# A change to a kernel

A Trainium2 kernel in raw Bass. Each change is traced through the code before it is run; then its result is given, and at the end why.

## The inputs

From the reference program:

~~~python
D_MODEL = 1024
BATCH = 1
SEQ = 512
DEPTH = 1
CHUNK = 64
HEAD_DIM = 64
SWA_Q_HEADS = 8
SWA_KV_HEADS = 2
SWA_WINDOW = 128
WINDOW_CHUNKS = SWA_WINDOW // CHUNK
SWA_BLOCK = 128
FOX_HEADS = 4
SB_HEADS = 4
ATTN_BLOCK = 128
MIX_HEADS = SWA_Q_HEADS + FOX_HEADS + SB_HEADS
MIX_WIDTH = MIX_HEADS * HEAD_DIM
A_Q = SWA_Q_HEADS * HEAD_DIM
A_KV = SWA_KV_HEADS * HEAD_DIM
B_W = FOX_HEADS * HEAD_DIM
C_W = SB_HEADS * HEAD_DIM
IN_SPLITS = (A_Q, A_KV, A_KV, B_W, B_W, B_W, FOX_HEADS, C_W, C_W, C_W)
IN_WIDTH = A_Q + 2 * A_KV + 3 * B_W + FOX_HEADS + 3 * C_W
N_EXPERTS = 32
TOP_K = 4
D_EXPERT = D_MODEL
SWIGLU_LIMIT = 7.0
SWIGLU_ALPHA = 1.702
EXPERT_BLOCK = 256
EPS = 1e-5
kernel_name = "hybrid_chunk_causal_swa_fox_stickbreak_moe"
_drawn_inputs = setup_inputs
def setup_inputs(seed: int = 0) -> dict:
    key = jax.random.key(seed)
    ks = jax.random.split(key, 20)
    nrm = lambda k, shape, s: jax.random.normal(k, shape, jnp.float32) * s
    d = D_MODEL
    return {
        "x": nrm(ks[0], (BATCH, SEQ, d), 1.0),
        "c": nrm(ks[1], (BATCH, d), 1.0),
        "norm1_gain": 1.0 + nrm(ks[2], (DEPTH, d), 0.05),
        "norm2_gain": 1.0 + nrm(ks[3], (DEPTH, d), 0.05),
        "ada_w": nrm(ks[4], (DEPTH, d, 6 * d), 0.5 * d ** -0.5),
        "ada_b": nrm(ks[5], (DEPTH, 6 * d), 0.02),
        "w_in": nrm(ks[6], (DEPTH, d, IN_WIDTH), d ** -0.5),
        "attn_sinks": nrm(ks[7], (DEPTH, SWA_Q_HEADS), 1.0),
        "forget_bias": 1.0 + nrm(ks[8], (DEPTH, FOX_HEADS), 0.5),
        "mix_out_gain": 1.0 + nrm(ks[9], (DEPTH, MIX_WIDTH), 0.05),
        "w_out": nrm(ks[10], (DEPTH, MIX_WIDTH, d), MIX_WIDTH ** -0.5),
        "router_w": nrm(ks[11], (DEPTH, d, N_EXPERTS), d ** -0.5),
        "router_b": nrm(ks[12], (DEPTH, N_EXPERTS), 0.01),
        "expert_w_gate_up": nrm(ks[13], (DEPTH, N_EXPERTS, d, 2 * D_EXPERT), d ** -0.5),
        "expert_b_gate_up": nrm(ks[14], (DEPTH, N_EXPERTS, 2 * D_EXPERT), 0.02),
        "expert_w_down": nrm(ks[15], (DEPTH, N_EXPERTS, D_EXPERT, d), D_EXPERT ** -0.5),
        "expert_b_down": nrm(ks[16], (DEPTH, N_EXPERTS, d), 0.02),
        "final_gain": 1.0 + nrm(ks[17], (d,), 0.05),
    }
def setup_inputs(seed=0):
    import zlib
    import numpy as np
    out = dict(_drawn_inputs(seed))
    spreads = {}
    factors = {'attn_sinks': 64.0,
     'mix_out_gain': 2.738,
     'router_b': 12.698,
     'expert_b_gate_up': 8.0,
     'expert_b_down': 21.518}
    for name, (base, spread) in spreads.items():
        noise = np.random.default_rng([zlib.crc32(name.encode()), seed]).standard_normal(out[name].shape)
        drawn = base * np.exp(spread * noise) if base else spread * noise
        out[name] = __import__('jax').numpy.asarray(drawn.astype(out[name].dtype))
    for name, factor in factors.items():
        out[name] = (out[name] * factor).astype(out[name].dtype)
    return out
~~~

## The kernel

This version passes the check below. Parts that the changes do not touch are left out, as marked.

~~~python
from contextlib import ExitStack
import concourse.bass as bass
from concourse import mybir
F32 = mybir.dt.float32
F32R = mybir.dt.float32r
I32 = mybir.dt.int32
U32 = mybir.dt.uint32
ALU = mybir.AluOpType
ACT = mybir.ActivationFunctionType
AX = mybir.AxisListType
P = 128
SEQ, D = 512, 1024
NT, NK = SEQ // P, D // P
HD = 64
CW = 512
SWA_Q, SWA_KV, FOX, SB = 8, 2, 4, 4
HEADS = SWA_Q + FOX + SB
NE, TOPK = 32, 4
MAX_PASSES = NE + (SEQ * TOPK - NE) // P
NP_TAB = MAX_PASSES + 1
AB = 3
LIMIT, ALPHA, EPS = 7.0, 1.702, 1e-5
NEG = -1e30
QSCALE = HD ** -0.5
SLOTS = 6
# ... lines 26 to 29 left out
UPC = NK // KQ
# ... lines 31 to 35 left out
C_QA, C_KA, C_VA = 0, 512, 640
C_QF, C_KF, C_VF, C_FL = 768, 1024, 1280, 1536
C_QS, C_KS, C_VS = 1540, 1796, 2052
KB = 1024
def build_program(nc, x, c, norm1_gain, norm2_gain, ada_w, ada_b, w_in, attn_sinks, forget_bias,
                  mix_out_gain, w_out, router_w, router_b, w_gu, b_gu, w_dn, b_dn, final_gain, out):
    ctx = ExitStack()
    with ctx:
        base = (nc.sbuf_base + 31) // 32 * 32
        def at(name, shape, dt, offset):
            return nc.alloc_sbuf_tensor_at(name, shape, dt, offset=base + offset)
        ring = at("ring", [P, SLOTS, NK, CW], F32, 0)
# ... lines 48 to 56 left out
        ones = small("ones", [P, P], F32)
# ... lines 58 to 77 left out
        R1, R2, R3, R4 = R0 + 16 * KB, R0 + 32 * KB, R0 + 48 * KB, R0 + 86 * KB
        x_in = at("x_in", [P, NT, D], F32, R0)
        o = at("o", [P, NT, D], F32, R0)
        h2_row = at("h2_row", [P, NT, D], F32, R0)
        mod1 = at("mod1", [P, 2 * D], F32, R1)
# ... lines 83 to 88 stand in the diff
        h2T = at("h2T", [P, NK, SEQ], F32, R2)
        qaT = at("qaT", [P, 4, SEQ], F32, R3)
        kaT = at("kaT", [P, SEQ], F32, R3 + 8 * KB)
        qfT = at("qfT", [P, 2, SEQ], F32, R3 + 10 * KB)
        kfT = at("kfT", [P, 2, SEQ], F32, R3 + 14 * KB)
# ... lines 94 to 97 left out
        vf = at("vf", [P, NT, 4 * HD], F32, R3 + 29 * KB + 512)
        vs = at("vs", [P, NT, 4 * HD], F32, R3 + 33 * KB + 512)
        mod2 = at("mod2", [P, 4 * D], F32, R3)
        resid = at("resid", [P, NT, D], F32, R3 + 16 * KB)
# ... lines 102 to 113 stand in the diff
        causal_add = at("causal_add", [P, P], F32, R4 + 19 * KB)
        tail = R4 + 20 * KB
        flog = at("flog", [P, NT, FOX], F32, tail)
        fwork = at("fwork", [P, NT, FOX], F32, tail + 64)
        fbias = at("fbias", [P, FOX], F32, tail + 128)
        cumf_col = at("cumf_col", [P, NT, FOX], F32, tail + 160)
# ... lines 120 to 123 left out
        lfox = at("lfox", [P, NT, FOX], F32, tail2 + 256)
        mtmp = at("mtmp", [P, 4], F32, tail2 + 320)
        c_col = at("c_col", [P, 4, NK], F32, tail2 + 352)
        assert base + tail + 224 + 640 <= nc.sbuf_usable_end
# ... lines 128 to 134 stand in the diff
        top = at("top", [P, NT, 8], F32, R3 + 33 * KB + 640)
# ... lines 136 to 189 left out
        bank = [ctx.enter_context(nc.psum_tensor(f"bank{i}", [P, 512], F32)) for i in range(8)]
# ... lines 191 to 193 left out
        mod_dram = nc.dram_tensor("mod_row_dram", [1, 4 * D], F32, kind="Internal").ap()
        def sem(name):
            return ctx.enter_context(nc.semaphore(name))
        ring_loaded = [sem(f"ring_loaded{i}") for i in range(SLOTS)]
        (consts, c_in, x_got, gain_got, mod1_bias, small_got, late_got, x_again, bdn_got, bgu_got) = (sem(n) for n in (
            "consts", "c_in", "x_got", "gain_got", "mod1_bias", "small_got", "late_got", "x_again", "bdn_got", "bgu_got"))
        dve_chain, act_chain = sem("dve_chain"), sem("act_chain")
        c_sig, c_ready = sem("c_sig"), sem("c_ready")
        ssq_ready, var_ready, std_ready = sem("ssq_ready"), sem("var_ready"), sem("std_ready")
# ... lines 203 to 212 stand in the diff
        hss_ready, hstd_ready, o_norm, ot_done, ot_read = (sem(n) for n in ("hss_ready", "hstd_ready", "o_norm", "ot_done", "ot_read"))
        mix_done, mix_read, x2_ready = sem("mix_done"), sem("mix_read"), sem("x2_ready")
        h2_ready, h2t_done, h2t_read, h2_stored = (sem(n) for n in ("h2_ready", "h2t_done", "h2t_read", "h2_stored"))
        router_done, gate_z, gate_e, gates_ready, mask_ready, rank_done, tables_ready = (sem(n) for n in (
# ... lines 217 to 242 left out
        win_v = w_in[0].rearrange("(k p) n -> p k n", p=P)
        wout_v = w_out[0].rearrange("(k p) n -> p k n", p=P)
        PROJ = [(0, "T", t * P, qaT[:, t, :], QSCALE) for t in range(4)]
        PROJ += [
# ... lines 247 to 264 stand in the diff
        proj_chunk, ada2_chunk = [], []
# ... lines 266 to 322 stand in the diff
            with sp.Fori(1, n_passes + 1) as p:
                e_now = sp.value_load(etab_i[0:1, bass.ds(p, 1)], min_val=0, max_val=NE - 1)
                e_before = sp.value_load(etab_i[0:1, bass.ds(p - 1, 1)], min_val=0, max_val=NE - 1)
                done = [sp.snap(p * UTURNS + (i + 1 - UTURNS)) for i in range(UTURNS)]
                before = {v: sp.snap(p * 16 + (v - 1) * 16) for v in sorted(set(load0))}
                with sp.If(e_now != e_before):
                    for ch in range(CHUNKS):
                        src = expert_chunk(e_now, ch)
# ... lines 331 to 339 left out
        def _(pool):
# ... lines 341 to 365 left out
            for h in range(4):
                pool.wait_ge(consts, 15 + h)
# ... lines 368 to 373 stand in the diff
                   allow_small_or_imprecise_dtypes=True).then_inc(consts, 1)
            def fetch_tokens():
                g.indirect_dma_start(
                    out=x_rows[:], out_offset=None, in_=h2_dram, in_offset=bass.IndirectOffsetOnAxis(ap=ids[:, 0:1], axis=0),
                    bounds_check=SEQ - 1, oob_is_err=True).then_inc(x_rows_got, 16)
# ... lines 379 to 419 left out
        def _(sc):
            a = nc.scalar
            chain = [0]
            def link(ins):
                chain[0] += 1
                ins.then_inc(act_chain, 1)
                sc.wait_ge(act_chain, chain[0])
# ... lines 427 to 443 left out
            for n in range(NT):
                for half in range(2):
# ... lines 446 to 466 stand in the diff
                cols = SEQ if kind == "swa" else (n + 1) * P
# ... lines 468 to 482 stand in the diff
                    first = HD if n == 0 else 0
                    sc.wait_ge(max_ready, u + 1)
                    for t in range(4):
                        a.activation(soft[:, b, t * P + first:(t + 1) * P], score[:, b, t * P + first:(t + 1) * P],
# ... lines 487 to 493 stand in the diff
                else:
# ... lines 495 to 509 stand in the diff
            sc.wait_ge(pv_done, NU)
            sc.wait_ge(row_stored, 16 * len(ada2_chunk))
            sc.dma_start(mod2[:], mod_dram.broadcast_to([P, 4 * D])).then_inc(late_got, 16)
# ... lines 513 to 623 left out
        def _(ve):
            v = nc.vector
            chain = [0]
            def link(ins):
                chain[0] += 1
                ins.then_inc(dve_chain, 1)
                ve.wait_ge(dve_chain, chain[0])
            def wide(ap, n, m):
                return ap.unsqueeze(2).broadcast_to([P, n, m])
# ... lines 633 to 655 left out
            for n in range(NT):
                if n >= 2:
                    ve.wait_ge(ht_done, 2 * (n - 1))
                link(v.scalar_tensor_tensor(h_row[:, n % 2], x_in[:, n], rstd[:, n:n + 1], mod1[:, D:2 * D], ALU.mult, ALU.mult))
                v.tensor_tensor(h_row[:, n % 2], h_row[:, n % 2], mod1[:, 0:D], ALU.add).then_inc(h_ready, 1)
            link(v.memset(stay_from[:], 1.0))
# ... lines 662 to 670 stand in the diff
                else:
                    ins = v.scalar_tensor_tensor(acc_m, w, c_col[:, 2, k:k + 1], acc_m, ALU.mult, ALU.add)
                    if k == NK - 1:
                        ins.then_inc(acc_ready, 1)
                    else:
                        link(ins)
# ... lines 677 to 715 stand in the diff
                ve.wait_ge(exp_ready, 5 * (u + 1))
                link(v.tensor_tensor(lrow[:, n, :], lrow[:, n, :], sinkd[:, n, :], ALU.add))
                link(v.reciprocal(lrow[:, n, :], lrow[:, n, :]))
                if u >= AB:
                    ve.wait_ge(pt_done, u - AB + 1)
                v.tensor_tensor(prob[:, b].rearrange("p (t j) -> p t j", t=4)[:, :, first:],
                                soft[:, b].rearrange("p (t j) -> p t j", t=4)[:, :, first:],
                                wide(lrow[:, n, :], 4, P - first), ALU.mult).then_inc(swa_ready, 1)
            def fox_outputs(u):
                kind, n, h = ATT[u]
                if kind == "fox" and h == FOX - 1:
# ... lines 727 to 733 stand in the diff
                diag = slice(n * P, (n + 1) * P)
                if kind == "swa":
# ... lines 736 to 742 stand in the diff
                    link(v.scalar_tensor_tensor(mrow[:, u, :], mtmp[:], -1.0, neg_sink[:], ALU.mult, ALU.min))
                    v.tensor_tensor(sinkd[:, n, :], mrow[:, u, :], neg_sink[:], ALU.subtract).then_inc(max_ready, 1)
                elif kind == "fox":
# ... lines 746 to 752 stand in the diff
                    link(v.tensor_reduce(mtmp[:, 0:1], score[:, b, 0:cols], AX.X, ALU.max))
                    v.tensor_scalar(mrow[:, u, 0:1], mtmp[:, 0:1], -1.0, None, ALU.mult).then_inc(max_ready, 1)
                else:
                    ve.wait_ge(sb_read, u - SB0 + 1)
                    v.tensor_tensor(score[:, b, diag], score[:, b, diag], low_strict[:], ALU.mult).then_inc(score_read, 1)
                    link(v.tensor_tensor(soft[:, b, diag], soft[:, b, diag], tri_incl[:, 0:P], ALU.max))
                    link(v.tensor_tensor_scan(stay_from[:, 0:cols][:, ::-1], soft[:, b, 0:cols][:, ::-1],
                                              ones[:, 0:1].broadcast_to([P, cols]), 1.0, ALU.mult, ALU.mult))
# ... lines 761 to 770 stand in the diff
                ve.wait_ge(o_read_v, NT)
# ... lines 772 to 958 left out
        @block.tensor
# ... lines 960 to 968 stand in the diff
            for i in range(4):
# ... lines 970 to 972 left out
            for n in range(NT):
                pe.wait_ge(h_ready, n + 1)
                for half in range(2):
                    if n >= 2:
                        pe.wait_ge(ht_read, 2 * (n - 2) + half + 1)
                    for k in range(4):
                        kk = 4 * half + k
                        mm = t.transpose(bank[2 + 2 * (n % 2) + half][:, k * P:(k + 1) * P], h_row[:, n % 2, kk * P:(kk + 1) * P], ident[:])
                    mm.then_inc(ht_done, 1)
# ... lines 982 to 1033 stand in the diff
                        for a in range(2):
                            half = slice(HD * a, HD * a + HD)
                            first = HD if n == 0 else 0
                            mm = t.matmul(dst[half, tt * P + first:(tt + 1) * P], qaT[half, tt, n * HD:(n + 1) * HD],
                                          kaT[half, k0:(n + 1) * HD], start=True, stop=True)
                else:
                    q, kk = (qfT, kfT) if kind == "fox" else (qsT, ksT)
                    half = slice(HD * (h % 2), HD * (h % 2) + HD)
                    mm = t.matmul(dst[:, 0:(n + 1) * P], q[half, h // 2, n * P:(n + 1) * P], kk[half, h // 2, 0:(n + 1) * P],
                                  start=True, stop=True)
                mm.then_inc(score_done, 1)
            def transpose_probs(u):
                kind, n, h = ATT[u]
                if kind == "swa":
                    pe.wait_ge(swa_ready, u + 1)
                elif kind == "fox":
# ... lines 1050 to 1058 stand in the diff
                else:
                    for m in range(4 if kind == "swa" else n + 1):
                        mm = t.transpose(dst[:, m * P:(m + 1) * P], prob[:, b, m * P:(m + 1) * P], ident[:])
                mm.then_inc(pt_done, 1)
            def times_values(u):
                kind, n, h = ATT[u]
# ... lines 1065 to 1071 stand in the diff
                    vals = va[:, n // 2] if n % 2 else (va[0:HD, 0] if n == 0 else va_mid[:, n // 2 - 1])
                    q0 = (n % 2) * HD
                    for tt in range(4):
                        for a in range(2):
                            head = tt + 4 * a
                            mm = t.matmul(dst[q0:q0 + HD, head * HD:(head + 1) * HD],
# ... lines 1078 to 1094 stand in the diff
                mm.then_inc(pv_done, 1)
# ... lines 1096 to 1106 stand in the diff
            for n in range(NT):
                pe.wait_ge(o_norm, n + 1)
# ... lines 1109 to 1124 left out
            def router(n):
# ... lines 1126 to 1128 left out
                for k in range(NK):
                    mm = t.matmul(bank[0][:, n * NE:(n + 1) * NE], h2T[:, k, n * P:(n + 1) * P], rw[:, k, :],
                                  start=(k == 0), stop=(k == NK - 1))
                if n == NT - 1:
                    mm.then_inc(router_done, 1)
            for n in range(NT):
# ... lines 1135 to 1145 stand in the diff
                h2_transposed(n)
# ... lines 1147 to 1245 left out
def kernel(**inputs):
# ... lines 1247 to 1252 left out
    for name in _INS:
        a = _np.ascontiguousarray(inputs[name])
        arrays[f"in_{name}_dram"] = a
        args.append(nc.dram_tensor(f"in_{name}_dram", a.shape, _mybir.dt.from_np(a.dtype), kind="ExternalInput").ap())
    args.append(nc.dram_tensor("out_0_dram", (1, SEQ, D), _mybir.dt.float32, kind="ExternalOutput").ap())
# ... lines 1258 to 1260 left out
~~~

## The check

Each version is built for the chip and then run in the instruction-level simulator with its race detector on. The run must end, and the outputs must be finite and agree with the reference within bounds. A version can fail by a data race, a semaphore race, a deadlock, NaN or inf, wrong values, a read of memory that it has not written, or a refusal by the build. The simulator fills memory that was never written with NaN and refuses most reads of bytes that still belong to an earlier tile.

## Change 1, to the kernel above

~~~diff
--- before.py
+++ after.py
@@ -83,6 +83,7 @@
         cumf_row = at("cumf_row", [P, FOX, SEQ], F32, R1)
         alibi = at("alibi", [P, 4, P], F32, R1 + 10 * KB)
         c_rep = at("c_rep", [P, NK, P], F32, R1 + 12 * KB)
+        ada_acc = at("ada_acc", [P, 2, CW], F32, R1)
         stay_from = at("stay_from", [P, SEQ + 8], F32, R1 + 12 * KB)
         hT = at("hT", [P, NK, SEQ], F32, R2)
         oT = at("oT", [P, NK, SEQ], F32, R2)
@@ -102,12 +103,13 @@
         head_gain = at("head_gain", [P, NK], F32, R3 + 37 * KB + 512)
         gain = at("gain", [P, D], F32, R4)
         h_row = at("h_row", [P, 2, D], F32, R4 + 4 * KB)
-        ada_acc = at("ada_acc", [P, 2, CW], F32, R4)
         mod_row = at("mod_row", [1, 2, CW], F32, R4 + 12 * KB)
         score = at("score", [P, AB, SEQ], F32, R4)
         soft = at("soft", [P, AB, SEQ], F32, R4 + 6 * KB)
-        prob = at("prob", [P, AB, SEQ], F32, R2)
-        probT = at("probT", [P, AB, SEQ], F32, R2 + 6 * KB)
+        spare = (SLOTS - 1) * NK * CW * 4
+        prob = at("prob", [P, AB, SEQ], F32, spare)
+        probT = at("probT", [P, AB, SEQ], F32, spare + 6 * KB)
+        lfb = at("lfb", [P, 2, NT, P], F32, spare + 12 * KB)
         tri_incl = at("tri_incl", [P, SEQ], F32, R4 + 16 * KB)
         tri_strict = at("tri_strict", [P, P], F32, R4 + 18 * KB)
         low_strict = at("low_strict", [P, P], F32, R4 + 18 * KB + 512)
@@ -128,7 +130,6 @@
         osq = at("osq", [P, D], F32, R4)
         hss = at("hss", [P, NT, HEADS], F32, R4 + 4 * KB)
         gain2 = at("gain2", [P, D], F32, R4 + 12 * KB + 512)
-        lfb = at("lfb", [P, NT, FOX, P], F32, R4 + 4 * KB)
         rw = at("rw", [P, NK, NE], F32, R3 + 32 * KB)
         rb = at("rb", [P, NE], F32, R3 + 33 * KB)
         logit = at("logit", [P, NT, NE], F32, R3 + 33 * KB + 128)
@@ -203,10 +204,10 @@
         ada_done, ada_read = sem("ada_done"), sem("ada_read")
         h_ready, ht_done, ht_read = sem("h_ready"), sem("ht_done"), sem("ht_read")
         proj_done, proj_read = sem("proj_done"), sem("proj_read")
-        fz_ready, fl_ready, lfb_ready, cumf_done, cumf_read = (sem(n) for n in (
-            "fz_ready", "fl_ready", "lfb_ready", "cumf_done", "cumf_read"))
+        fz_ready, fl_ready, lfb_ready = sem("fz_ready"), sem("fl_ready"), sem("lfb_ready")
         score_done, score_read, max_ready, exp_ready, swa_ready, tri_ready, sb_read, stick_ready = (sem(n) for n in (
             "score_done", "score_read", "max_ready", "exp_ready", "swa_ready", "tri_ready", "sb_read", "stick_ready"))
+        lf_ready = sem("lf_ready")
         acc_ready, sum_done, row_ready, row_stored = (sem(n) for n in ("acc_ready", "sum_done", "row_ready", "row_stored"))
         bias_got = [sem(f"bias_got{i}") for i in range(2)]
         pt_done, pt_read, pv_done, o_read_a, o_read_v = (sem(n) for n in ("pt_done", "pt_read", "pv_done", "o_read_a", "o_read_v"))
@@ -247,18 +248,24 @@
             (1, "T", 0, kaT[:], 1.0),
             (1, "V", (P, 2 * P, [0, P, 2 * P, 3 * P]), va[:], 1.0),
             (1, "V", (P, 2 * P, [HD, HD + P, HD + 2 * P]), va_mid[:], 1.0),
-            (1, "T", 256, qfT[:, 0, :], QSCALE),
-            (1, "T", 384, qfT[:, 1, :], QSCALE),
         ]
-        PROJ += [(2, "V", (0, 256 + FOX, [n * P]), (vs[:, n, :], flog[:, n, :]), 1.0) for n in range(NT)]
-        PROJ += [
-            (3, "T", 0, kfT[:, 0, :], 1.0),
-            (3, "T", P, kfT[:, 1, :], 1.0),
-            (3, "V", (256, 512, [0, P]), vf[:, 0:2, :], 1.0),
-            (3, "V", (256, 512, [2 * P, 3 * P]), vf[:, 2:4, :], 1.0),
-        ]
-        PROJ += [(4, "T", j * P, t, s) for j, (t, s) in enumerate((
+        SWA_JOBS = len(PROJ)
+        PROJ += [(1, "V", (256, 512, [2 * n * P, (2 * n + 1) * P]), vs[:, 2 * n:2 * n + 2, :], 1.0) for n in range(NT // 2)]
+        PROJ += [(2, "T", j * P, t, s) for j, (t, s) in enumerate((
             (qsT[:, 0, :], QSCALE), (qsT[:, 1, :], QSCALE), (ksT[:, 0, :], 1.0), (ksT[:, 1, :], 1.0)))]
+        SB_JOBS = len(PROJ)
+        PROJ += [(3, "V", (0, 256 + FOX, [n * P]), (vf[:, n, :], flog[:, n, :]), 1.0) for n in range(NT)]
+        GATE_JOBS = len(PROJ)
+        qk = [(4, "T", j * P, t, s) for j, (t, s) in enumerate((
+            (qfT[:, 0, :], QSCALE), (qfT[:, 1, :], QSCALE), (kfT[:, 0, :], 1.0), (kfT[:, 1, :], 1.0)))]
+        cum = [(None, "cum_col", None, cumf_col[:].rearrange("p n h -> p (n h)"), 1.0)]
+        cum += [(None, "cum_row", h, cumf_row[:, h, :], 1.0) for h in range(FOX)]
+        for k in range(4):
+            PROJ += [qk[k], cum[k]]
+        PROJ += cum[4:]
+        JOBS_OF = {}
+        for j in range(SWA_JOBS, len(PROJ)):
+            JOBS_OF.setdefault(j - SWA_JOBS, []).append(j)
         def ada_chunk(i):
             return [(0, CW, ada_v[:, :, i * CW:(i + 1) * CW])]
         STREAM = [(ada_chunk(i), ada_done, i + 1) for i in range(4)]
@@ -266,57 +273,69 @@
         win_parts = [
             [((2 * t + h) * HD, (2 * t + h + 1) * HD, win_v[:, :, C_QA + (4 * h + t) * HD:C_QA + (4 * h + t + 1) * HD])
              for t in range(4) for h in range(2)],
-            [(0, CW, win_v[:, :, C_KA:C_KA + CW])],
-            [(0, 256, win_v[:, :, C_VS:C_VS + 256]), (256, 256 + FOX, win_v[:, :, C_FL:C_FL + FOX])],
-            [(0, CW, win_v[:, :, C_KF:C_KF + CW])],
+            [(0, 256, win_v[:, :, C_KA:C_KA + 256]), (256, CW, win_v[:, :, C_VS:C_VS + 256])],
             [(0, CW, win_v[:, :, C_QS:C_QS + CW])],
+            [(0, 256, win_v[:, :, C_VF:C_VF + 256]), (256, 256 + FOX, win_v[:, :, C_FL:C_FL + FOX])],
+            [(0, CW, win_v[:, :, C_QF:C_QF + CW])],
         ]
-        for i, parts in enumerate(win_parts):
-            proj_chunk.append(len(STREAM))
-            STREAM.append((parts, proj_done, sum(1 for g in PROJ if g[0] <= i)))
-            for _ in range(1 if i in (0, 4) else 2):
+        for i in ("W0", "W1", "A", "A", "A", "W2", "A", "W3", "A", "A", "W4", "A", "A"):
+            if i == "A":
                 m = len(ada2_chunk)
                 ada2_chunk.append(len(STREAM))
                 STREAM.append((ada_chunk(4 + m), acc_ready, m + 1))
+            else:
+                i = int(i[1])
+                proj_chunk.append(len(STREAM))
+                STREAM.append((win_parts[i], proj_done, max(j + 1 for j, job in enumerate(PROJ) if job[0] == i)))
         OUT0 = len(STREAM)
         STREAM += [([(0, CW, wout_v[:, :, i * CW:(i + 1) * CW])], mix_done, 2 * NT) for i in range(2)]
-        G0 = len(STREAM)
+        RING0 = SLOTS - 1
+        def slot_at(g):
+            return g % RING0
         loads = [0] * SLOTS
         ring_value = []
         for g, (parts, _, _) in enumerate(STREAM):
-            loads[g % SLOTS] += len(parts)
-            ring_value.append(16 * loads[g % SLOTS])
+            loads[slot_at(g)] += len(parts)
+            ring_value.append(16 * loads[slot_at(g)])
+        G0 = len(STREAM)
+        EXPERT_SLOTS = [slot_at(G0), slot_at(G0 + 1), slot_at(G0 + 2), SLOTS - 1, slot_at(G0 + 3), slot_at(G0 + 4)]
+        EXPERT_FREE = [STREAM[G0 - RING0 + i][1:] for i in range(3)] + [None] + [STREAM[G0 - RING0 + i][1:] for i in (3, 4)]
         def slot_of(ch):
-            return (G0 + ch) % SLOTS
+            return EXPERT_SLOTS[ch]
         ADA_STEPS = [(m, k) for m in range(len(ada2_chunk)) for k in range(NK)]
-        PER_JOB = -(-len(ADA_STEPS) // (len(PROJ) - 1))
+        STEPS_TO = [min(min(3 * (j + 1), 24) + 4 * max(0, j - 9), len(ADA_STEPS)) for j in range(len(PROJ))]
         def ada_chunks_over(j):
-            return min((j + 1) * PER_JOB, len(ADA_STEPS)) // NK
+            return STEPS_TO[j] // NK if j >= 0 else 0
         load0 = [loads[slot_of(ch)] + 1 for ch in range(CHUNKS)]
         def expert_chunk(e, ch):
             src, n = (w_gu, ch) if ch < GU_CHUNKS else (w_dn, ch - GU_CHUNKS)
             return src[0, bass.ds(e, 1)].rearrange("a (k p) n -> p (a k) n", p=P)[:, :, n * CW:(n + 1) * CW]
         ATT = [("swa", ch, 0) for ch in range(SEQ // HD)]
+        SB0 = len(ATT)
+        ATT += [("sb", n, h) for n in range(NT) for h in range(SB)]
         FOX0 = len(ATT)
         ATT += [("fox", n, h) for n in range(NT) for h in range(FOX)]
-        SB0 = len(ATT)
-        ATT += [("sb", n, h) for n in range(NT) for h in range(SB)]
         NU = len(ATT)
+        PT2 = SB0 + 10
         N_CONST = 19
         def turns(eng, p):
             return [eng.snap(p * UTURNS + (i + 1)) for i in range(UTURNS + 1)]
+        def pt_bank(u):
+            return bank[2] if u < PT2 else bank[2 + u % 2]
         block = ctx.enter_context(nc.Block())
         @block.sync
         def _(sp):
             for g, (parts, _, _) in enumerate(STREAM):
-                s = g % SLOTS
-                if g >= SLOTS:
-                    sp.wait_ge(STREAM[g - SLOTS][1], STREAM[g - SLOTS][2])
+                s = slot_at(g)
+                if g >= RING0:
+                    sp.wait_ge(STREAM[g - RING0][1], STREAM[g - RING0][2])
                 for a, b, src in parts:
                     sp.dma_start(ring[:, s, :, a:b], src).then_inc(ring_loaded[s], 16)
             for ch in range(CHUNKS):
-                g = G0 + ch - SLOTS
-                sp.wait_ge(STREAM[g][1], STREAM[g][2])
+                if EXPERT_FREE[ch] is None:
+                    sp.wait_ge(pv_done, NU)
+                else:
+                    sp.wait_ge(EXPERT_FREE[ch][0], EXPERT_FREE[ch][1])
                 sp.dma_start(ring[:, slot_of(ch)], expert_chunk(0, ch)).then_inc(ring_loaded[slot_of(ch)], 16)
             sp.wait_ge(tables_ready, 1)
             n_passes = sp.value_load(passes_i[0:1, 0:1], min_val=NE, max_val=MAX_PASSES)
@@ -368,6 +387,17 @@
                 g.iota(expert_of_row[32 * h:32 * h + 32, :], [[0, P]], base=0, channel_multiplier=1,
                        allow_small_or_imprecise_dtypes=True).then_inc(consts, 1)
             pool.wait_ge(consts, N_CONST)
+            for m in range(len(ada2_chunk)):
+                if m >= 2:
+                    pool.wait_ge(row_ready, m - 1)
+                    pool.dma_start(mod_dram[:, (m - 2) * CW:(m - 1) * CW], mod_row[:, m % 2]).then_inc(row_stored, 16)
+                    pool.wait_ge(row_stored, 16 * (m - 1))
+                elif m == 0:
+                    pool.wait_ge(ht_done, 2 * NT)
+                pool.dma_start(mod_row[:, m % 2], ada_b[:, (4 + m) * CW:(5 + m) * CW]).then_inc(bias_got[m % 2], 16)
+            for m in range(len(ada2_chunk) - 2, len(ada2_chunk)):
+                pool.wait_ge(row_ready, m + 1)
+                pool.dma_start(mod_dram[:, m * CW:(m + 1) * CW], mod_row[:, m % 2]).then_inc(row_stored, 16)
             g.iota(iota_e[:], [[1, NE]], base=0, channel_multiplier=0,
                    allow_small_or_imprecise_dtypes=True).then_inc(consts, 1)
             g.iota(iota_p[:], [[1, NP_TAB]], base=0, channel_multiplier=0,
@@ -446,21 +476,11 @@
                     sc.wait_ge(ht_done, 2 * n + half + 1)
                     a.copy(hT[:, 4 * half:4 * half + 4, n * P:(n + 1) * P],
                            bank[2 + 2 * (n % 2) + half][:].rearrange("p (k t) -> p k t", k=4)).then_inc(ht_read, 1)
-            for m in range(len(ada2_chunk)):
-                if m >= 2:
-                    sc.wait_ge(row_ready, m - 1)
-                    sc.dma_start(mod_dram[:, (m - 2) * CW:(m - 1) * CW], mod_row[:, m % 2]).then_inc(row_stored, 16)
-                    sc.wait_ge(row_stored, 16 * (m - 1))
-                elif m == 0:
-                    sc.wait_ge(ht_done, 2 * NT)
-                sc.dma_start(mod_row[:, m % 2], ada_b[:, (4 + m) * CW:(5 + m) * CW]).then_inc(bias_got[m % 2], 16)
-            for m in range(len(ada2_chunk) - 2, len(ada2_chunk)):
-                sc.wait_ge(row_ready, m + 1)
-                sc.dma_start(mod_dram[:, m * CW:(m + 1) * CW], mod_row[:, m % 2]).then_inc(row_stored, 16)
-            sc.wait_ge(fz_ready, 1)
-            link(a.activation(fwork[:], flog[:], ACT.Abs))
-            link(a.activation(fwork[:], fwork[:], ACT.Exp, scale=-1.0))
-            a.activation(fwork[:], fwork[:], ACT.Ln, bias=1.0).then_inc(fl_ready, 1)
+            def softplus():
+                sc.wait_ge(fz_ready, 1)
+                link(a.activation(fwork[:], flog[:], ACT.Abs))
+                link(a.activation(fwork[:], fwork[:], ACT.Exp, scale=-1.0))
+                a.activation(fwork[:], fwork[:], ACT.Ln, bias=1.0).then_inc(fl_ready, 1)
             def transposed(u):
                 kind, n, _ = ATT[u]
                 rows = HD if (kind, n) == ("swa", 0) else P
@@ -468,15 +488,15 @@
                 sc.wait_ge(pt_done, u + 1)
                 if u >= AB:
                     sc.wait_ge(pv_done, u - AB + 1)
-                a.copy(probT[0:rows, u % AB, 0:cols], bank[3 + u % 2][0:rows, 0:cols]).then_inc(pt_read, 1)
+                a.copy(probT[0:rows, u % AB, 0:cols], pt_bank(u)[0:rows, 0:cols]).then_inc(pt_read, 1)
             def outputs(u):
                 kind, n, h = ATT[u]
                 if kind == "swa" and n % 2 == 1:
                     sc.wait_ge(pv_done, u + 1)
-                    a.copy(o[:, n // 2, 0:512], bank[5 + (n // 2) % 2][:]).then_inc(o_read_a, 1)
+                    a.copy(o[:, n // 2, 0:512], bank[4 + (n // 2) % 2][:]).then_inc(o_read_a, 1)
                 if kind == "sb" and h == SB - 1:
                     sc.wait_ge(pv_done, u + 1)
-                    a.copy(o[:, n, 768:1024], bank[7 - n % 2][:, 0:256]).then_inc(o_read_a, 1)
+                    a.copy(o[:, n, 768:1024], bank[4 + n % 2][:, 0:256]).then_inc(o_read_a, 1)
             for u, (kind, n, h) in enumerate(ATT):
                 b, cols = u % AB, (n + 1) * P
                 if kind == "swa":
@@ -487,7 +507,7 @@
                                      ACT.Exp, bias=mrow[:, u, t:t + 1], accum_out=lrow[:, n, t:t + 1]).then_inc(exp_ready, 1)
                     a.activation(sinkd[:, n, :], sinkd[:, n, :], ACT.Exp).then_inc(exp_ready, 1)
                 elif kind == "fox":
-                    sc.wait_ge(max_ready, u + 1)
+                    sc.wait_ge(max_ready, SB0 + u - FOX0 + 1)
                     sc.wait_ge(pt_done, u - AB + 1)
                     a.activation(prob[:, b, 0:cols], score[:, b, 0:cols], ACT.Exp, bias=mrow[:, u, 0:1],
                                  accum_out=lfox[:, n, h:h + 1]).then_inc(tri_ready, 1)
@@ -495,15 +515,18 @@
                     i = u - SB0
                     sc.wait_ge(score_done, u + 1)
                     if i < AB:
-                        sc.wait_ge(tri_ready, SB0 - FOX0)
+                        sc.wait_ge(exp_ready, 5 * SB0)
+                        sc.wait_ge(swa_ready, u - AB + 1)
                     else:
                         sc.wait_ge(stick_ready, i - AB + 1)
-                    a.activation(soft[:, b, 0:cols], bank[b][:, 0:cols], ACT.Sigmoid, scale=-1.0)
-                    a.activation(score[:, b, 0:cols], bank[b][:, 0:cols], ACT.Sigmoid).then_inc(sb_read, 1)
+                    a.activation(soft[:, b, 0:cols], bank[u % 2][:, 0:cols], ACT.Sigmoid, scale=-1.0)
+                    a.activation(score[:, b, 0:cols], bank[u % 2][:, 0:cols], ACT.Sigmoid).then_inc(sb_read, 1)
                 if u >= 1:
                     transposed(u - 1)
                 if u >= 3:
                     outputs(u - 3)
+                if u == GATE_JOBS - SWA_JOBS:
+                    softplus()
             transposed(NU - 1)
             for u in range(NU - 3, NU):
                 outputs(u)
@@ -662,9 +685,9 @@
             ve.wait_ge(ht_done, 2 * NT)
             def ada_step(m, k):
                 g, acc_m = ada2_chunk[m], ada_acc[:, m % 2]
-                w = ring[:, g % SLOTS, k, :]
+                w = ring[:, slot_at(g), k, :]
                 if k == 0:
-                    ve.wait_ge(ring_loaded[g % SLOTS], ring_value[g])
+                    ve.wait_ge(ring_loaded[slot_at(g)], ring_value[g])
                     if m >= 2:
                         ve.wait_ge(sum_done, m - 1)
                     link(v.tensor_scalar(acc_m, w, c_col[:, 2, 0:1], None, ALU.mult))
@@ -677,39 +700,44 @@
             def ada_row(m):
                 ve.wait_ge(sum_done, m + 1)
                 ve.wait_ge(bias_got[m % 2], 16 * (m // 2 + 1))
-                v.tensor_tensor(mod_row[:, m % 2], bank[2 + m % 2][0:1, :], mod_row[:, m % 2], ALU.add).then_inc(row_ready, 1)
-            for j, (i, kind, cols, dst, scale) in enumerate(PROJ):
+                v.tensor_tensor(mod_row[:, m % 2], bank[3][0:1, :], mod_row[:, m % 2], ALU.add).then_inc(row_ready, 1)
+            def project(j):
+                i, kind, cols, dst, scale = PROJ[j]
+                src = bank[6 + j % 2]
+                if kind == "cum_col":
+                    ve.wait_ge(fl_ready, 1)
+                    v.scalar_tensor_tensor(flog[:], flog[:], 0.0, fwork[:], ALU.min, ALU.subtract).then_inc(lf_ready, 1)
+                    ve.wait_ge(lf_ready, 1)
+                    for h in range(2):
+                        repeat_head(h)
                 ve.wait_ge(proj_done, j + 1)
-                src = bank[6 + j % 2]
-                if kind != "V":
+                if kind == "cum_row":
+                    v.tensor_copy(dst, src[:]).then_inc(proj_read, 1)
+                    if cols + 2 < FOX:
+                        repeat_head(cols + 2)
+                elif kind == "cum_col":
+                    v.tensor_copy(dst, src[:, 0:NT * FOX]).then_inc(proj_read, 1)
+                elif kind == "T":
                     v.tensor_scalar(dst, src[:], scale, None, ALU.mult).then_inc(proj_read, 1)
-                elif i == 2:
+                elif i == 3:
                     link(v.tensor_copy(dst[1], src[:, 256:256 + FOX]))
                     v.tensor_copy(dst[0], src[:, 0:256]).then_inc(proj_read, 1)
                 else:
                     w = cols[1] - cols[0]
                     m = len(cols[2])
                     v.tensor_copy(dst, src[:, 0:m * w].rearrange("p (m w) -> p m w", m=m)).then_inc(proj_read, 1)
-                if (i, kind) == (2, "V") and cols[2] == [3 * P]:
+                if j == GATE_JOBS - 1:
                     ve.wait_ge(proj_read, j + 1)
                     v.tensor_tensor(flog[:], flog[:], fbias[:].unsqueeze(1).broadcast_to([P, NT, FOX]), ALU.add).then_inc(fz_ready, 1)
-                if j >= 2:
-                    for m in range(ada_chunks_over(j - 3), ada_chunks_over(j - 2)):
-                        ada_row(m)
-                for m, k in ADA_STEPS[PER_JOB * j:PER_JOB * (j + 1)]:
+                for m in range(ada_chunks_over(j - 3), ada_chunks_over(j - 2)):
+                    ada_row(m)
+                for m, k in ADA_STEPS[STEPS_TO[j - 1] if j else 0:STEPS_TO[j]]:
                     ada_step(m, k)
-            for m in range(ada_chunks_over(len(PROJ) - 3), len(ada2_chunk)):
-                ada_row(m)
-            ve.wait_ge(fl_ready, 1)
-            link(v.scalar_tensor_tensor(flog[:], flog[:], 0.0, fwork[:], ALU.min, ALU.subtract))
-            v.tensor_copy(lfb[:].rearrange("p n h m -> p (n h) m"),
-                          wide(flog[:].rearrange("p n h -> p (n h)"), NT * FOX, P)).then_inc(lfb_ready, 1)
-            ve.wait_ge(cumf_done, 1)
-            v.tensor_copy(cumf_col[:].rearrange("p n h -> p (n h)"), bank[4][:, 0:NT * FOX]).then_inc(cumf_read, 1)
-            for h in range(FOX):
-                ve.wait_ge(cumf_done, h + 2)
-                v.tensor_copy(cumf_row[:, h, :], bank[(5, 0, 1, 2)[h]][:]).then_inc(cumf_read, 1)
-            ve.wait_ge(cumf_read, 1 + FOX)
+            def repeat_head(h):
+                v.tensor_copy(lfb[:, h % 2], wide(flog[:, :, h], NT, P)).then_inc(lfb_ready, 1)
+            for j in range(SWA_JOBS):
+                project(j)
+            ve.wait_ge(proj_read, SWA_JOBS)
             def swa_normalize(u):
                 n, b = ATT[u][1], u % AB
                 first = HD if n == 0 else 0
@@ -727,7 +755,7 @@
                     ve.wait_ge(pv_done, u + 1)
                     link(v.reciprocal(lfox[:, n, :], lfox[:, n, :]))
                     v.tensor_tensor(o[:, n, 512:768].rearrange("p (h d) -> p h d", h=FOX),
-                                    bank[7 - n % 2][:, 0:256].rearrange("p (h d) -> p h d", h=FOX),
+                                    bank[4 + n % 2][:, 0:256].rearrange("p (h d) -> p h d", h=FOX),
                                     wide(lfox[:, n, :], FOX, HD), ALU.mult).then_inc(o_read_v, 1)
             for u, (kind, n, h) in enumerate(ATT):
                 b, cols = u % AB, (n + 1) * P
@@ -736,7 +764,7 @@
                     first = HD if n == 0 else 0
                     s4 = score[:, b].rearrange("p (t j) -> p t j", t=4)[:, :, first:]
                     ve.wait_ge(score_done, u + 1)
-                    v.tensor_tensor(s4, bank[b][:].rearrange("p (t j) -> p t j", t=4)[:, :, first:],
+                    v.tensor_tensor(s4, bank[u % 2][:].rearrange("p (t j) -> p t j", t=4)[:, :, first:],
                                     alibi[:, :, first:], ALU.add).then_inc(score_read, 1)
                     ve.wait_ge(score_read, u + 1)
                     link(v.tensor_reduce(mtmp[:], s4, AX.X, ALU.max))
@@ -746,7 +774,9 @@
                     ve.wait_ge(score_done, u + 1)
                     if u >= FOX0 + AB:
                         ve.wait_ge(tri_ready, u - AB + 1 - FOX0)
-                    v.scalar_tensor_tensor(score[:, b, 0:cols], bank[b][:, 0:cols], cumf_col[:, n, h:h + 1],
+                    else:
+                        ve.wait_ge(stick_ready, u - AB + 1 - SB0)
+                    v.scalar_tensor_tensor(score[:, b, 0:cols], bank[u % 2][:, 0:cols], cumf_col[:, n, h:h + 1],
                                            cumf_row[:, h, 0:cols], ALU.add, ALU.subtract).then_inc(score_read, 1)
                     ve.wait_ge(score_read, u + 1)
                     link(v.tensor_tensor(score[:, b, diag], score[:, b, diag], causal_add[:], ALU.add))
@@ -761,10 +791,16 @@
                     ve.wait_ge(score_read, u + 1)
                     ve.wait_ge(pt_done, u - AB + 1)
                     v.tensor_tensor(prob[:, b, 0:cols], score[:, b, 0:cols], stay_from[:, 1:cols + 1], ALU.mult).then_inc(stick_ready, 1)
-                if u >= 1 and ATT[u - 1][0] == "swa":
-                    swa_normalize(u - 1)
+                if kind == "swa":
+                    swa_normalize(u)
+                for j in JOBS_OF.get(u - 1, ()):
+                    project(j)
+                if u == FOX0 - 1:
+                    ve.wait_ge(proj_read, len(PROJ))
                 if u >= 3:
                     fox_outputs(u - 3)
+            for u in range(NU - 3, NU):
+                fox_outputs(u)
             ve.wait_ge(pv_done, NU)
             for n in range(NT):
                 ve.wait_ge(o_read_a, NT + n + 1)
@@ -960,9 +996,9 @@
         def _(pe):
             t = nc.tensor
             def ada(g, i):
-                pe.wait_ge(ring_loaded[g % SLOTS], ring_value[g])
+                pe.wait_ge(ring_loaded[slot_at(g)], ring_value[g])
                 for k in range(NK):
-                    mm = t.matmul(bank[i % 2][:], c_rep[:, k, :], ring[:, g % SLOTS, k, :], start=(k == 0), stop=(k == NK - 1))
+                    mm = t.matmul(bank[i % 2][:], c_rep[:, k, :], ring[:, slot_at(g), k, :], start=(k == 0), stop=(k == NK - 1))
                 mm.then_inc(ada_done, 1)
             pe.wait_ge(consts, N_CONST)
             pe.wait_ge(c_ready, 1)
@@ -982,52 +1018,53 @@
             pe.wait_ge(ht_read, 2 * NT)
             def ada_sum(m):
                 pe.wait_ge(acc_ready, m + 1)
-                if m >= 2:
-                    pe.wait_ge(row_ready, m - 1)
-                t.matmul(bank[2 + m % 2][0:1, :], ones[:, 0:1], ada_acc[:, m % 2], start=True, stop=True).then_inc(sum_done, 1)
-            for j, (i, kind, cols, dst, scale) in enumerate(PROJ):
-                g = proj_chunk[i]
-                pe.wait_ge(ring_loaded[g % SLOTS], ring_value[g])
+                if m >= 1:
+                    pe.wait_ge(row_ready, m)
+                t.matmul(bank[3][0:1, :], ones[:, 0:1], ada_acc[:, m % 2], start=True, stop=True).then_inc(sum_done, 1)
+            def project(j):
+                i, kind, cols, dst, scale = PROJ[j]
                 if j >= 2:
                     pe.wait_ge(proj_read, j - 1)
-                w, dstb = ring[:, g % SLOTS], bank[6 + j % 2]
-                if kind == "V":
-                    c0, c1, tokens = cols
-                    for m, t0 in enumerate(tokens):
+                dstb = bank[6 + j % 2]
+                if kind == "cum_col":
+                    pe.wait_ge(lf_ready, 1)
+                    for n in range(NT):
+                        for m in range(n + 1):
+                            mm = t.matmul(dstb[:, n * FOX:(n + 1) * FOX], ones[:] if m < n else tri_incl[:, 0:P], flog[:, m, :],
+                                          start=(m == 0), stop=(m == n))
+                elif kind == "cum_row":
+                    pe.wait_ge(lfb_ready, cols + 1)
+                    for m in range(NT):
+                        mm = t.matmul(dstb[:, m * P:SEQ], lfb[:, cols % 2, m, :], tri_incl[:, 0:SEQ - m * P],
+                                      start=(m == 0), stop=(m == NT - 1))
+                else:
+                    g = proj_chunk[i]
+                    pe.wait_ge(ring_loaded[slot_at(g)], ring_value[g])
+                    w = ring[:, slot_at(g)]
+                    if kind == "V":
+                        c0, c1, tokens = cols
+                        for m, t0 in enumerate(tokens):
+                            for k in range(NK):
+                                mm = t.matmul(dstb[:, m * (c1 - c0):(m + 1) * (c1 - c0)], hT[:, k, t0:t0 + P], w[:, k, c0:c1],
+                                              start=(k == 0), stop=(k == NK - 1))
+                    else:
                         for k in range(NK):
-                            mm = t.matmul(dstb[:, m * (c1 - c0):(m + 1) * (c1 - c0)], hT[:, k, t0:t0 + P], w[:, k, c0:c1],
-                                          start=(k == 0), stop=(k == NK - 1))
-                else:
-                    for k in range(NK):
-                        mm = t.matmul(dstb[:], w[:, k, cols:cols + P], hT[:, k, :], start=(k == 0), stop=(k == NK - 1))
+                            mm = t.matmul(dstb[:], w[:, k, cols:cols + P], hT[:, k, :], start=(k == 0), stop=(k == NK - 1))
                 mm.then_inc(proj_done, 1)
-                if j >= 1:
-                    for m in range(ada_chunks_over(j - 2), ada_chunks_over(j - 1)):
-                        ada_sum(m)
-            for m in range(ada_chunks_over(len(PROJ) - 2), len(ada2_chunk)):
-                ada_sum(m)
-            pe.wait_ge(lfb_ready, 1)
-            for n in range(NT):
-                for j in range(n + 1):
-                    mm = t.matmul(bank[4][:, n * FOX:(n + 1) * FOX], ones[:] if j < n else tri_incl[:, 0:P], flog[:, j, :],
-                                  start=(j == 0), stop=(j == n))
-            mm.then_inc(cumf_done, 1)
-            for h in range(FOX):
-                for j in range(NT):
-                    mm = t.matmul(bank[(5, 0, 1, 2)[h]][:, j * P:SEQ], lfb[:, j, h, :], tri_incl[:, 0:SEQ - j * P],
-                                  start=(j == 0), stop=(j == NT - 1))
-                mm.then_inc(cumf_done, 1)
-            pe.wait_ge(cumf_read, 1 + FOX)
-            pe.wait_ge(proj_read, len(PROJ))
-            pe.wait_ge(row_ready, len(ada2_chunk))
+                for m in range(ada_chunks_over(j - 2), ada_chunks_over(j - 1)):
+                    ada_sum(m)
+            for j in range(SWA_JOBS):
+                project(j)
             def scores(u):
                 kind, n, h = ATT[u]
-                if u >= AB:
-                    if ATT[u - AB][0] == "sb":
-                        pe.wait_ge(sb_read, u - AB - SB0 + 1)
+                if u >= 2:
+                    if ATT[u - 2][0] == "sb":
+                        pe.wait_ge(sb_read, u - 2 - SB0 + 1)
                     else:
-                        pe.wait_ge(score_read, u - AB + 1)
-                dst = bank[u % AB]
+                        pe.wait_ge(score_read, u - 2 + 1)
+                if u in (0, SB0, FOX0):
+                    pe.wait_ge(proj_read, {0: SWA_JOBS, SB0: SB_JOBS, FOX0: len(PROJ)}[u])
+                dst = bank[u % 2]
                 if kind == "swa":
                     k0 = 0 if n == 0 else (n - 1) * HD
                     for tt in range(4):
@@ -1050,9 +1087,13 @@
                     pe.wait_ge(tri_ready, u - FOX0 + 1)
                 else:
                     pe.wait_ge(stick_ready, u - SB0 + 1)
-                if u >= 2:
+                if 1 <= u <= PT2:
+                    pe.wait_ge(pt_read, u)
+                elif u >= 2:
                     pe.wait_ge(pt_read, u - 1)
-                dst, b = bank[3 + u % 2], u % AB
+                if u == PT2:
+                    pe.wait_ge(row_ready, len(ada2_chunk))
+                dst, b = pt_bank(u), u % AB
                 if kind == "swa" and n == 0:
                     for tt in range(4):
                         mm = t.transpose(dst[0:HD, tt * P:(tt + 1) * P], prob[:, b, tt * P + HD:(tt + 1) * P], ident[:])
@@ -1065,7 +1106,7 @@
                 b = u % AB
                 pe.wait_ge(pt_read, u + 1)
                 if kind == "swa":
-                    dst = bank[5 + (n // 2) % 2]
+                    dst = bank[4 + (n // 2) % 2]
                     if n % 2 == 0 and n >= 4:
                         pe.wait_ge(o_read_a, n // 2 - 1)
                     rows = HD if n == 0 else P
@@ -1078,17 +1119,15 @@
                                           probT[0:rows, b, tt * P + a * HD:tt * P + (a + 1) * HD],
                                           vals[0:rows, a * HD:(a + 1) * HD], start=True, stop=True)
                 else:
-                    dst = bank[7 - n % 2]
+                    dst = bank[4 + n % 2]
                     vals = vf if kind == "fox" else vs
-                    if h == 0 and kind == "fox" and n == 1:
-                        pe.wait_ge(o_read_a, NT)
-                    if h == 0 and kind == "fox" and n >= 2:
-                        pe.wait_ge(o_read_v, n - 1)
-                    if h == 0 and kind == "sb":
-                        if n < 2:
-                            pe.wait_ge(o_read_v, n + 3)
+                    if h == 0:
+                        if kind == "sb":
+                            pe.wait_ge(o_read_a, 3 + n if n < 2 else NT + n - 1)
+                        elif n < 2:
+                            pe.wait_ge(o_read_a, NT + 3 + n)
                         else:
-                            pe.wait_ge(o_read_a, NT + n - 1)
+                            pe.wait_ge(o_read_v, n - 1)
                     for m in range(n + 1):
                         mm = t.matmul(dst[:, h * HD:(h + 1) * HD], probT[:, b, m * P:(m + 1) * P], vals[:, m, h * HD:(h + 1) * HD],
                                       start=(m == 0), stop=(m == n))
@@ -1096,11 +1135,13 @@
             scores(0)
             scores(1)
             for u in range(NU):
+                transpose_probs(u)
                 if u + 2 < NU:
                     scores(u + 2)
-                transpose_probs(u)
                 if u >= 1:
                     times_values(u - 1)
+                for j in JOBS_OF.get(u, ()):
+                    project(j)
             times_values(NU - 1)
             pe.wait_ge(sb_read, SB * NT)
             pe.wait_ge(pt_read, NU)
@@ -1135,11 +1176,11 @@
                 pe.wait_ge(ot_read, 2 * n + 2 if n < NT - 1 else 2 * NT)
                 for half in range(2):
                     g, i = OUT0 + half, 2 * n + half
-                    pe.wait_ge(ring_loaded[g % SLOTS], ring_value[g])
+                    pe.wait_ge(ring_loaded[slot_at(g)], ring_value[g])
                     if i >= 4:
                         pe.wait_ge(mix_read, i - 3)
                     for k in range(NK):
-                        mm = t.matmul(bank[i % 4][:], oT[:, k, n * P:(n + 1) * P], ring[:, g % SLOTS, k, :],
+                        mm = t.matmul(bank[i % 4][:], oT[:, k, n * P:(n + 1) * P], ring[:, slot_at(g), k, :],
                                       start=(k == 0), stop=(k == NK - 1))
                     mm.then_inc(mix_done, 1)
             for n in range(NT):
~~~

### Trace

1. Hunks in order.
- Layout: `ada_acc` goes from R4 to R1. `prob`, `probT` and a smaller `lfb` go to ring slot 5.
- Semaphores: `cumf_done` and `cumf_read` go, `lf_ready` comes.
- `PROJ`, `win_parts` and `STREAM` are reordered. The ring has five slots until the experts, `EXPERT_SLOTS` and `STEPS_TO` are new, and units run swa, sb, fox.
- Pool takes over the `mod_row` DMAs. ACT gets `softplus()` inside its loop and new banks.
- DVE and PE get `project(j)`, with jobs after the seventh interleaved with attention. Scores use banks 0/1, transposes 2 (later 2/3), `ada_sum` 3, outputs 4/5, projections 6/7.

2. Space. `spare` = 5·8·512·4 = 81920 bytes, the start of slot 5. `prob` takes 6 KiB, `probT` 6 KiB, `lfb` 2·4·128·4 = 4 KiB: 16 KiB, the whole slot. `g % RING0` never gives 5, so no stream load lands there. The expert load of that slot waits `pv_done` NU, after every PE read of the three.

3. Job numbers. SWA_JOBS=7, SB_JOBS=13, GATE_JOBS=17. Then 17 qk, 18 cum_col, 19 qk, 20 row0, 21 qk, 22 row1, 23 qk, 24 row2, 25 row3: 26 jobs. Weight columns: W1 holds K/V of SWA and VS; W2 QS/KS; W3 VF plus FL at 256; W4 QF/KF. The destinations match these.

4. Ring. Stream indices: ada 0-3, W0 4, W1 5, A 6-8, W2 9, A 10, W3 11, A 12-13, W4 14, A 15-16, out 17-18. G0=19. Expert slots are [4,0,1,5,2,3], and their free conditions come from indices 14,15,16,none,17,18, whose slots are 4,0,1,-,2,3. They match. Releases for W0..W4 are `proj_done` 4, 9, 13, 17, 24, each the last job reading that chunk.

5. Can the loader deadlock? Index 10 (m=3) waits `proj_done` 9. `STEPS_TO` is 24 at j=7..9 and 28 at j=10, so m=3 is first needed in DVE job 10. Index 14 waits `proj_done` 13 and is needed by job 17. Index 15 waits `acc_ready` 4 (job 11) and is needed in job 16. Index 16 waits `proj_done` 17 and is needed in job 18. No cycle.

6. Does `ada_acc` collide at R1? `mod1` was there; its last read raises `h_ready`, PE's transposes follow, and DVE waits `ht_done` 8 before the first `ada_step`. At the other end, `cumf_row` head 0 covers `ada_acc[:,0]` and head 1 covers `ada_acc[:,1]`. Chunk 6 ends at step 56 (job 17). PE sums it in job 18, and DVE's `ada_row(6)` in job 19 waits `sum_done` 7, before the head 0 copy in job 20. Chunk 7 ends in job 19, is summed in PE job 20, and `ada_row(7)` in job 21 waits `sum_done` 8, before head 1 in job 22. `alibi` at R1+10 KiB is untouched.

7. Bank 3 has one ada row at a time: `ada_sum(m)` waits `row_ready` m. Chunk ends are at least two jobs apart, so row m-1 comes no later than the DVE job that ends chunk m, whose `acc_ready` PE blocks on. The transposes take bank 3 from u=19; at u=PT2=18 PE waits `row_ready` 8, which DVE gives in job 21, its iteration 15.

8. Transposes in bank 2: for 1≤u≤18 PE waits `pt_read` u, ACT's copy of u-1. ACT makes that copy in iteration u, after work needing only `scores(u)`, issued at PE iteration u-2. At u=20 bank 2 needs u=18's copy: `pt_read` 19 is the wait. The Trainium skill's PSUM page calls for guarding by bank × quadrant; this does.

9. Score banks. `scores(u)` waits on u-2: `sb_read` for sb, whose increment is on the second Sigmoid, else `score_read`. `scores(8)` waits `score_read` 7, right. `scores(24)` waits `sb_read` 15 and `proj_read` 26.

10. Output banks. Sb n=0 in bank 4 waits `o_read_a` 3 (pair 2), n=1 waits 4, n=2 waits 5. Fox n=0 waits 7 (sb n=2), n=1 waits 8, n=2 waits `o_read_v` 1. ACT reaches `outputs(19)` at u=22, before PE needs it for u=24. Totals of 8 and NT still match the waits after the loop.

11. The gate chain. DVE job 16 runs in iteration 10 and gives `fz_ready`; PE ran it at u=9. ACT's `softplus` follows its iteration 10. DVE job 18, in iteration 12, waits `fl_ready`, gives `lf_ready`, and fills both `lfb` halves. PE's job 18 at u=11 waits `lf_ready`. Does DVE iteration 12 need anything PE issues after that? Before it gives `lf_ready` it needs `score_done` 13 (issued at u=10), `sb_read` 5 and `pt_done` 10: none. The loop does not close on itself. `repeat_head(2)` overwrites half 0 after `proj_done` 21, that is after its matmuls.

12. Reuse of score, soft and prob. Sb u=8 writes `soft` slot 2; `swa_ready` 6 covers u=5. Fox u=24 writes `score` slot 0; `stick_ready` 14 covers u=21. Fox `max_ready` becomes 8+(u-24)+1, right as sb gives none. Prob and probT keep `pt_done` and `pv_done` waits at distance 3. `cumf_col` and `cumf_row` are written by iteration 19, with a `proj_read` 26 self-wait before fox.

13. Early dependencies. `scores(8)` at PE u=6 waits `proj_read` 13; job 12 ran at PE u=5, and DVE's iteration 6 reads it without further PE work. `hT` now survives, since `prob` left R2. `stay_from[cols]` stays 1.0 because n still rises.

14. Pool. Stores and bias loads keep their full `row_stored` and `bias_got` waits; `mod_row` at R4+12 KiB misses `score` and `soft`. The later iotas are merely delayed; waiters on `consts` above 19 lie in left-out lines. Fox now uses `mrow[:, u]` with u up to 39 instead of 23; the allocation of `mrow` is left out, so its extent cannot be confirmed.

15. Forecast. No printed line leaves an unordered access, cycle or wrong index. The riskiest new access is `cumf_row` over `ada_acc`, closed by `ve.wait_ge(sum_done, m + 1)` in `ada_row`. The residual doubt is the unseen size of `mrow`. The expected outcome is a pass.

Verdict before the run: it passes the check (chance of passing: 77 in 100).

### Result

The version passed the check.

## Why change 1 passed

A near version deadlocked:

~~~text
DeadlockException: Deadlock detected!
simulate(): machine quiescent with 5 timeline(s) still parked — deadlock:
  Core 0: PE waits for ACT, ACT waits for DVE, DVE waits for PE.
  The program has branches, so an instruction said to be still to come may never run.
  Core 0: PE is stuck at I-3127 (EventSemaphore, just before kernel.py:1102): tri_ready (Sem138) is 0 and must be >= 1. ACT I-788 (Activation, kernel.py:512) would add 1, but comes 2 instructions after I-787, where ACT is stuck; 15 more instructions would add to it.
[cut]
~~~

From that version to this one:

~~~diff
--- before.py
+++ after.py
@@ -508,5 +508,5 @@
                     a.activation(sinkd[:, n, :], sinkd[:, n, :], ACT.Exp).then_inc(exp_ready, 1)
                 elif kind == "fox":
-                    sc.wait_ge(max_ready, u + 1)
+                    sc.wait_ge(max_ready, SB0 + u - FOX0 + 1)
                     sc.wait_ge(pt_done, u - AB + 1)
                     a.activation(prob[:, b, 0:cols], score[:, b, 0:cols], ACT.Exp, bias=mrow[:, u, 0:1],
~~~

The change moves the stick-breaking units ahead of the fox units, and those units never increment `max_ready`. The easiest place to break is therefore ACT's fox wait, `sc.wait_ge(max_ready, SB0 + u - FOX0 + 1)`. SB0 is 8 and FOX0 is 24. The eight swa units leave `max_ready` at 8, and the first fox unit, u=24, makes it 9. The formula gives 8+24-24+1 = 9; at u=39 it gives 24, the final total. In the kernel before the change fox followed swa directly, so `u + 1` gave the same 9 at u=8.

The near version keeps `sc.wait_ge(max_ready, u + 1)`, which asks for 25 at u=24, more than the 24 increments in the program. ACT never reaches the `Exp` that increments `tri_ready`. PE stops in `transpose_probs(24)` at `pe.wait_ge(tri_ready, u - FOX0 + 1)`, the printed "tri_ready (Sem138) is 0 and must be >= 1". The "15 more instructions" are the other fox units. PE now transposes before `scores(u + 2)`, so `scores(26)` is never issued. DVE likely stops at `score_done` 27 with `max_ready` at 10, which fits "DVE waits for PE". The deciding rule, that a wait must not exceed the increments that can arrive before it, comes from the code's counts and the message.

On a chip. No chip run of this version is shown, and a pass in the simulator leaves that open.

The trace in hindsight. Step 12 decided it: `max_ready` "becomes 8+(u-24)+1, right as sb gives none" recounts to 9 for u=24 and 24 for u=39. It did not name the deadlock that `u + 1` would cause, and step 15 ranked `cumf_row` over `ada_acc` as riskier.

Step 8 is false in "after work needing only scores(u)". ACT's fox work also waits `pt_done` u-2 (22 at u=24), and the copy of u-1 waits `pv_done` u-3 once u-1 is at least 3. Both come from earlier PE iterations, so its conclusion holds.

Step 14 rested on left-out lines for the extent of `mrow` and the `consts` waiters. The pass settles both for the checker.

To carry over. When work units are reordered, recompute every semaphore wait written from the unit index by counting only the units that increment that semaphore, at the first and last unit of each kind.
